# A change to a kernel

A Trainium2 kernel in Tile. Each change is traced through the code before it is run; then its result is given, and at the end why.

## The reference

~~~python
import math
import jax, jax.numpy as jnp
from jax import lax
import numpy as np
D_MODEL = 1024
BATCH = 1
SEQ = 1024
DEPTH = 1
N_META = 16
BLOCK_Q = 128
SB_HEADS = 8
SB_HEAD_DIM = 64
SB_WIDTH = SB_HEADS * SB_HEAD_DIM
DSA_HEADS = 8
DSA_HEAD_DIM = 64
DSA_WIDTH = DSA_HEADS * DSA_HEAD_DIM
IDX_HEADS = 8
IDX_DIM = 64
TOPK_MAX = 256
REL_BUCKETS = 32
REL_MAX_DIST = 128
LN_EPS = 1e-5
DEEPNORM_ALPHA = (2.0 * DEPTH) ** 0.25
DEEPNORM_BETA = (8.0 * DEPTH) ** -0.25
COLS = [SB_WIDTH, SB_WIDTH, SB_WIDTH, SB_WIDTH,
        DSA_WIDTH, DSA_HEAD_DIM, DSA_HEAD_DIM, DSA_WIDTH,
        IDX_HEADS * IDX_DIM, IDX_DIM, IDX_HEADS,
        D_MODEL, D_MODEL]
IN_COLS = sum(COLS)
kernel_name = "hybrid_stickbreak_dsa_gated"
def layer_norm(x, g, b):
    xf = x.astype(jnp.float32)
    mu = jnp.mean(xf, axis=-1, keepdims=True)
    var = jnp.mean(jnp.square(xf - mu), axis=-1, keepdims=True)
    return ((xf - mu) * lax.rsqrt(var + LN_EPS) * g.astype(jnp.float32) + b.astype(jnp.float32)).astype(x.dtype)
def rel_bucket(dist):
    max_exact = REL_BUCKETS // 2
    nf = jnp.maximum(dist, 1).astype(jnp.float32)
    large = max_exact + (jnp.log(nf / max_exact) / math.log(REL_MAX_DIST / max_exact)
                         * (REL_BUCKETS - max_exact)).astype(jnp.int32)
    large = jnp.minimum(large, REL_BUCKETS - 1)
    return jnp.where(dist < max_exact, dist, large)
def stick_breaking_block(q, k, v, q_pos):
    lk = k.shape[1]
    z = jnp.einsum('bqhd,bkhd->bhqk', q, k).astype(jnp.float32) * (SB_HEAD_DIM ** -0.5)
    mask = jnp.arange(lk)[None, :] < q_pos[:, None]
    log_beta = jax.nn.log_sigmoid(z)
    log_1m = jnp.where(mask, log_beta - z, 0.0)
    suffix = lax.cumsum(log_1m, axis=3, reverse=True) - log_1m
    a = jnp.where(mask, jnp.exp(log_beta + suffix), 0.0)
    return jnp.einsum('bhqk,bkhd->bqhd', a.astype(v.dtype), v)
def dsa_block(q, k, v, qi, ki, wi, q_pos, rel_bias, topk):
    lk = k.shape[1]
    s = jnp.einsum('bqhd,bkd->bqhk', qi, ki).astype(jnp.float32)
    score = jnp.einsum('bqhk,bqh->bqk', jax.nn.relu(s), wi.astype(jnp.float32))
    causal = jnp.arange(lk)[None, :] <= q_pos[:, None]
    score = jnp.where(causal[None], score, -jnp.inf)
    kb = min(topk, lk)
    _, idx = lax.top_k(score, kb)
    gather = jax.vmap(lambda a, i: a[i])
    k_sel = gather(k, idx)
    v_sel = gather(v, idx)
    logits = jnp.einsum('bqhd,bqkd->bqhk', q, k_sel).astype(jnp.float32) * (DSA_HEAD_DIM ** -0.5)
    dist = q_pos[None, :, None] - idx
    valid = dist >= 0
    bias = rel_bias[rel_bucket(jnp.maximum(dist, 0))].astype(jnp.float32)
    logits = logits + jnp.transpose(bias, (0, 1, 3, 2))
    logits = jnp.where(valid[:, :, None, :], logits, -1e30)
    p = jax.nn.softmax(logits, axis=-1)
    return jnp.einsum('bqhk,bqkd->bqhd', p.astype(v_sel.dtype), v_sel)
def hybrid_layer(h, w_in, b_gate, idx_kn_g, idx_kn_b, w_pa, w_pb, w_o, ln_g, ln_b, rel_bias, topk):
    bsz, t_len, _ = h.shape
    proj = h @ w_in
    offs = list(np.cumsum(COLS)[:-1])
    (q_a, k_a, v_a, z_a, q_b, k_b, v_b, z_b, qi, ki, wi, ga, gb) = jnp.split(proj, offs, axis=-1)
    q_a = q_a.reshape(bsz, t_len, SB_HEADS, SB_HEAD_DIM)
    k_a = k_a.reshape(bsz, t_len, SB_HEADS, SB_HEAD_DIM)
    v_a = v_a.reshape(bsz, t_len, SB_HEADS, SB_HEAD_DIM)
    q_b = q_b.reshape(bsz, t_len, DSA_HEADS, DSA_HEAD_DIM)
    qi = qi.reshape(bsz, t_len, IDX_HEADS, IDX_DIM)
    ki = layer_norm(ki, idx_kn_g, idx_kn_b)
    wi = wi * (IDX_HEADS ** -0.5 * IDX_DIM ** -0.5)
    gates = jax.nn.sigmoid(jnp.concatenate([ga, gb], axis=-1) + b_gate)
    g_a, g_b = gates[..., :D_MODEL], gates[..., D_MODEL:]
    pos = jnp.arange(t_len, dtype=jnp.int32)
    n_real = t_len - N_META
    bounds = [(0, N_META)] + [(N_META + i * BLOCK_Q, min(N_META + (i + 1) * BLOCK_Q, t_len))
                              for i in range((n_real + BLOCK_Q - 1) // BLOCK_Q)]
    outs_a, outs_b = [], []
    for (s0, e0) in bounds:
        qp = pos[s0:e0]
        outs_a.append(stick_breaking_block(q_a[:, s0:e0], k_a[:, :e0], v_a[:, :e0], qp))
        outs_b.append(dsa_block(q_b[:, s0:e0], k_b[:, :e0], v_b[:, :e0], qi[:, s0:e0],
                                ki[:, :e0], wi[:, s0:e0], qp, rel_bias, topk))
    y_a = jnp.concatenate(outs_a, axis=1).reshape(bsz, t_len, SB_WIDTH) * jax.nn.silu(z_a)
    y_b = jnp.concatenate(outs_b, axis=1).reshape(bsz, t_len, DSA_WIDTH) * jax.nn.silu(z_b)
    merged = g_a * (y_a @ w_pa) + g_b * (y_b @ w_pb)
    out = merged @ w_o
    return layer_norm(DEEPNORM_ALPHA * h + out, ln_g, ln_b)
def setup_inputs(seed: int = 0) -> dict:
    key = jax.random.key(seed)
    ks = jax.random.split(key, 16)
    f32 = jnp.float32
    n = lambda k, shape, s: (jax.random.normal(k, shape, f32) * s).astype(f32)
    return {
        "x": n(ks[0], (BATCH, SEQ, D_MODEL), 1.0),
        "meta_tokens": n(ks[1], (N_META, D_MODEL), 1.0),
        "ln_in_g": 1.0 + n(ks[2], (D_MODEL,), 0.02),
        "ln_in_b": n(ks[3], (D_MODEL,), 0.02),
        "rel_bias": n(ks[4], (REL_BUCKETS, DSA_HEADS), 0.5),
        "w_in": n(ks[5], (DEPTH, D_MODEL, IN_COLS), D_MODEL ** -0.5),
        "b_gate": n(ks[6], (DEPTH, 2 * D_MODEL), 0.02),
        "idx_kn_g": 1.0 + n(ks[7], (DEPTH, IDX_DIM), 0.02),
        "idx_kn_b": n(ks[8], (DEPTH, IDX_DIM), 0.02),
        "w_pa": n(ks[9], (DEPTH, SB_WIDTH, D_MODEL), SB_WIDTH ** -0.5 * DEEPNORM_BETA),
        "w_pb": n(ks[10], (DEPTH, DSA_WIDTH, D_MODEL), DSA_WIDTH ** -0.5 * DEEPNORM_BETA),
        "w_o": n(ks[11], (DEPTH, D_MODEL, D_MODEL), D_MODEL ** -0.5 * DEEPNORM_BETA),
        "ln_g": 1.0 + n(ks[12], (DEPTH, D_MODEL), 0.02),
        "ln_b": n(ks[13], (DEPTH, D_MODEL), 0.02),
    }
def reference(x, meta_tokens, ln_in_g, ln_in_b, rel_bias, w_in, b_gate, idx_kn_g, idx_kn_b,
              w_pa, w_pb, w_o, ln_g, ln_b):
    bsz, seq, d = x.shape
    topk = min(TOPK_MAX, seq // 4)
    meta = jnp.broadcast_to(meta_tokens[None].astype(x.dtype), (bsz, N_META, d))
    h = layer_norm(jnp.concatenate([meta, x], axis=1), ln_in_g, ln_in_b)
    for l in range(DEPTH):
        h = hybrid_layer(h, w_in[l], b_gate[l], idx_kn_g[l], idx_kn_b[l], w_pa[l], w_pb[l],
                         w_o[l], ln_g[l], ln_b[l], rel_bias, topk)
    return h[:, N_META:]
_drawn_inputs = setup_inputs
def setup_inputs(seed=0):
    import zlib
    import numpy as np
    out = dict(_drawn_inputs(seed))
    spreads = {}
    factors = {'meta_tokens': 8.0,
     'ln_in_g': 2.77,
     'ln_in_b': 2.962,
     'rel_bias': 8.0,
     'b_gate': 8.0,
     'idx_kn_g': 8.0,
     'idx_kn_b': 8.0,
     'w_pb': 4.227,
     'ln_g': 2.892,
     'ln_b': 2.747}
    for name, (base, spread) in spreads.items():
        noise = np.random.default_rng([zlib.crc32(name.encode()), seed]).standard_normal(out[name].shape)
        drawn = base * np.exp(spread * noise) if base else spread * noise
        out[name] = __import__('jax').numpy.asarray(drawn.astype(out[name].dtype))
    for name, factor in factors.items():
        out[name] = (out[name] * factor).astype(out[name].dtype)
    return out
~~~

## The kernel

This version passes the check below. Parts that the changes do not touch are left out, as marked.

~~~python
from contextlib import ExitStack
import concourse.bass as bass
import concourse.tile as tile
from concourse import mybir
from concourse._compat import with_exitstack
from concourse.masks import make_identity
F32 = mybir.dt.float32
F32R = mybir.dt.float32r
BF16 = mybir.dt.bfloat16
I32 = mybir.dt.int32
I16 = mybir.dt.int16
U16 = mybir.dt.uint16
AF = mybir.ActivationFunctionType
ALU = mybir.AluOpType
AX = mybir.AxisListType
PSUM = bass.MemoryType.PSUM
DRAM = bass.MemoryType.DRAM
D = 1024
KT = 8
NM = 16
S = 1024
T = S + NM
NB = 8
TOPK = 256
EPS = 1e-5
ALPHA = 2.0 ** 0.25
WI_SCALE = 8 ** -0.5 * 64 ** -0.5
FILL = -3.4028234663852886e38
BIG = 1e30
NBW = 400
NF = 127 + NBW
MM = 1.0 / 2400
TR = 0.107
HA = 0.3
HB = 0.15
HC = 0.9
HD = 0.6
HE = 1.0
HF = 0.7
HG = 0.6
WARM = 0
ACT_NORM = (3, 5, 7)
TK_END = 22
LAT_A = 0.0
LEAD_A = 2
LEAD_B = 2
LAT_B = 0.0
VA1 = 0.7
VB1 = 1.0
SA1 = 0.6
SB1 = 0.6
GATES_A = (1, 1, 1, 1)
GATES_B = (1, 1, 1, 3)
DSA0 = 0.0
Q_A, K_A, V_A, Z_A, Q_B, KV_B, Z_B, QI, KI, GA, GB = 0, 4, 8, 12, 16, 20, 21, 25, 29, 30, 38
N_WT = 46
def w_in_starts():
    st = [128 * i for i in range(25)]
    st += [3200 + 128 * i for i in range(4)]
    st += [3712]
    st += [3784 + 128 * i for i in range(16)]
    return st
def weave(*parts):
    live = [[g, max(total, 1e-6), a, b, 0.0] for g, total, a, b in parts]
    while live:
        p = min(live, key=lambda q: q[2] + (q[3] - q[2]) * q[4] / q[1])
        c = next(p[0], None)
        if c is None:
            live.remove(p)
        else:
            p[4] += c
def spread(total, own, want):
    lo, hi = 0.0, 1e3
    for _ in range(60):
        f = (lo + hi) / 2
        if sum(max(0.0, f * w - o) for o, w in zip(own, want)) < total:
            lo = f
        else:
            hi = f
    return [max(0.0, lo * w - o) for o, w in zip(own, want)]
class Feed:
    def __init__(self, gen):
        self.gen, self.owed = gen, 0.0
    def take(self, amount):
        self.owed += amount
        while self.owed > 1e-9:
            c = next(self.gen, None)
            if c is None:
                return
            self.owed -= c
            yield c
    def rest(self):
        yield from self.gen
def chain(*gens):
    for g in gens:
        yield from g
def alternate(*gens):
    gens = list(gens)
    while gens:
        for g in list(gens):
            c = next(g, None)
            if c is None:
                gens.remove(g)
            else:
                yield c
def run(gen):
    for _ in gen:
        pass
def key_chunks(j):
    lk = T - 128 * j
    k0 = 128 * j
    parts = {1040: [256, 512, 272], 912: [400, 512], 784: [272, 512], 656: [256, 400],
             528: [256, 272], 400: [400], 272: [272], 144: [144]}[lk]
    out = []
    for n in parts:
        if n < 256:
            out.append((k0 - (256 - n), 256, 256 - n))
        else:
            out.append((k0, n, 0))
        k0 += n
    return out
def off(j):
    return sum(T - 128 * i for i in range(j))
@with_exitstack
def layer_kernel(ctx: ExitStack, tc: tile.TileContext, x, meta, g_col, b_col, g_row, b_row, rel,
                 w_in, bgate, kn_g, kn_b, w_pa, w_pb, w_o, ln_g, ln_b, onehot, out):
    nc = tc.nc
    cst = ctx.enter_context(tc.tile_pool(name="cst", bufs=1))
    sb = ctx.enter_context(tc.tile_pool(name="sb", bufs=1))
    ps = ctx.enter_context(tc.tile_pool(name="ps", bufs=1, space=PSUM))
    dr = ctx.enter_context(tc.tile_pool(name="dr", bufs=1, space=DRAM))
    A, G, SY = nc.scalar, nc.gpsimd, nc.sync
    BUFS = dict(hT=8, wr=2, wh=3, wl=3, sm=4, sm2=9)
    pools = {}
    def open_pool(name, side="left", **bufs):
        pool = tc.tile_pool(name=name, bufs=1, reuse_waits="tile", side=side)
        p = pool.__enter__()
        for t, n in bufs.items():
            BUFS[t] = n
            pools[t] = p
        return pool, p
    def sbt(shape, dt, tag, name):
        return pools.get(tag, sb).tile(shape, dt, name=name, tag=tag, bufs=BUFS[tag])
    PSB = dict(pj=2, z=2, tr=3, pv=1)
    wk_pool, _ = open_pool("wk", sq=6, A=2, yt=1, gs=1)
    def after(ins, name):
        if name is not None:
            tc.add_manual_dep(ins.ins, name,
                              mybir.DependencyInfo(mybir.DependencyClass.NoSync, mybir.DependencyReason.DATA),
                              reason="program order")
    last_pe = [None]
    def pin(ins):
        after(ins, last_pe[0])
        last_pe[0] = ins.ins.name
    class Vector:
        mode, last = "free", None
        def __getattr__(self, op):
            def call(*args, **kw):
                ins = getattr(nc.vector, op)(*args, **kw)
                if self.mode != "free":
                    after(ins, self.last)
                if self.mode != "behind":
                    self.last = ins.ins.name
                return ins
            return call
    V = Vector()
    def mm(*args, **kw):
        pin(nc.tensor.matmul(*args, **kw))
    def tp(*args):
        pin(nc.tensor.transpose(*args))
    def pst(tag, name):
        return ps.tile([128, 512], F32, name=name, tag=tag, bufs=PSB[tag])
    def f(ap):
        return ap.bitcast(F32)
    ident = cst.tile([128, 128], F32, name="ident")
    make_identity(nc, ident)
    ident_h = cst.tile([128, 128], BF16, name="ident_h")
    V.tensor_copy(ident_h, ident)
    not_before = cst.tile([128, 128], BF16, name="not_before")
    V.memset(not_before, -30000.0)
    G.affine_select(not_before, not_before, [[-1, 128]], ALU.is_ge, 0.0, base=0, channel_multiplier=1)
    gc = cst.tile([128, KT], F32, name="gc")
    bc = cst.tile([128, KT], F32, name="bc")
    bg = cst.tile([128, 16], F32, name="bg")
    kg = cst.tile([128, 1], F32, name="kg")
    kb_ = cst.tile([128, 1], F32, name="kb_")
    tailm = cst.tile([128, 1], F32, name="tailm")
    st_all = cst.tile([128, NB + 1, 2], F32, name="st_all")
    eps = cst.tile([128, 1], F32, name="eps")
    V.memset(eps, EPS)
    def rstd_of(var):
        shape = list(var.shape)
        v, y, w = (sbt(shape, F32, "sm2", "v") for _ in range(3))
        A.activation(y, var, AF.Sqrt, bias=eps)
        V.tensor_scalar(v, var, EPS, None, op0=ALU.add)
        yield 0.3
        V.reciprocal(y, y)
        yield 0.2
        V.tensor_tensor(w, y, y, ALU.mult)
        yield 0.2
        V.tensor_tensor(w, w, v, ALU.mult)
        yield 0.2
        V.tensor_scalar(w, w, -0.5, 1.5, op0=ALU.mult, op1=ALU.add)
        yield 0.2
        V.tensor_tensor(var, y, w, ALU.mult)
        yield 0.2
    def rstd_col(var):
        y, w = (sbt([128, 1], F32, "sm2", "v") for _ in range(2))
        A.activation(y, var, AF.Sqrt, bias=eps)
        yield 0.3
        V.reciprocal(y, y)
        yield 0.2
        V.tensor_scalar(w, var, EPS, y, op0=ALU.add, op1=ALU.mult)
        yield 0.2
        V.tensor_scalar(w, w, y, -0.5, op0=ALU.mult, op1=ALU.mult)
        yield 0.2
        V.tensor_scalar(var, w, 1.5, y, op0=ALU.add, op1=ALU.mult)
        yield 0.2
    def moments(src, n, mv):
        s6 = sbt([128, 2, 6], F32, "sm", "s6")
        for hh in range(2):
            V.bn_stats(s6[:n, hh, :], src[:, 512 * hh:512 * hh + 512])
            yield 0.6
        V.bn_aggr(mv[:n], s6[:n])
        yield 0.1
    hT = [sbt([128, 2, T], F32R, "hT", f"hT{k}") for k in range(KT)]
    w0_pool, _ = open_pool("w0", side="right", wh0=6, wl0=6)
    def load_w(src, x=("", "")):
        out_ = []
        for i in range(2):
            raw = sbt([128, 512], F32, "wr", "wraw")
            SY.dma_start(raw, src[:, 512 * i:512 * i + 512])
            hi = sbt([128, 512], F32R, "wh" + x[i], "whi")
            lo = sbt([128, 512], F32R, "wl" + x[i], "wlo")
            A.activation(hi, raw, AF.Copy)
            G.tensor_tensor(lo, raw, f(hi), ALU.subtract)
            out_.append((hi, lo))
        return out_
    Q_CH = [(0, 0, 512), (1, 512, 512)]
    K_CH = [(0, 0, 348), (1, 348, 346), (2, 694, 346)]
    def product(w, p, o, c0, n):
        for k in range(KT):
            hi, lo = w[k // 4]
            wk = slice(128 * (k % 4), 128 * (k % 4) + 128)
            mm(p[:, o:o + n], hi[:, wk], hT[k][:, 0, c0:c0 + n], start=(k == 0), stop=False)
            mm(p[:, o:o + n], hi[:, wk], hT[k][:, 1, c0:c0 + n], start=False, stop=False)
            mm(p[:, o:o + n], lo[:, wk], hT[k][:, 0, c0:c0 + n], start=False, stop=(k == KT - 1))
            yield 3 * n * MM
    def projections(items, first=False):
        W, posts = {}, []
        if first:
            W[items[0][0]] = load_w(w_in[items[0][0]])
            yield 0.0
        for i, (wt, chunks, evac, post) in enumerate(items):
            left = [it[0] for it in items[i:]]
            if wt not in W:
                W[wt] = load_w(w_in[wt])
            if len({n_ for n_ in left if n_ in W}) < 2:
                for n_ in left:
                    if n_ not in W:
                        W[n_] = load_w(w_in[n_])
                        break
            for ci, c0, n in chunks:
                p = pst("pj", "pj")
                for k, cost in enumerate(product(W[wt], p, 0, c0, n)):
                    yield cost
                    while k >= 2 and posts:
                        c = next(posts[0], None)
                        if c is not None:
                            yield c
                            break
                        posts.pop(0)
                evac(ci, c0, n, p)
            if post:
                posts.append(post())
        for g in posts:
            yield from g
    SQ, SK, VS, SIL = {}, {}, {}, {}
    def q_item(wt, scale, key, chunks=Q_CH):
        def evac(ci, c0, n, p):
            a = sbt([128, 2, 512], F32R, "A", "aq")
            A.activation(a[:, 0], p, AF.Copy, scale=scale)
            V.scalar_tensor_tensor(a[:, 1], p, scale, f(a[:, 0]), op0=ALU.mult, op1=ALU.subtract)
            SQ[key, ci] = []
            for h in range(2):
                t = sbt([128, 2, 512], F32R, "sq", "sq")
                for o in (0, 64):
                    SY.dma_start(f(t[o:o + 64]), f(a[64 * h:64 * h + 64]))
                SQ[key, ci].append(t)
        return wt, chunks, evac, None
    def k_item(wt, key, rows, extra=None, post=None):
        def evac(ci, c0, n, p):
            if ci == 0:
                SK[key] = [sbt([128, T], F32R, "sk", "sk") for _ in rows]
            cs = slice(c0, c0 + n)
            for t, r in zip(SK[key], rows):
                A.activation(t[0:64, cs], p[r:r + 64, :n], AF.Copy)
                V.tensor_tensor(t[64:128, cs], p[r:r + 64, :n], f(t[0:64, cs]), ALU.subtract)
            if extra:
                extra(ci, c0, n, p)
        return wt, K_CH, evac, post
    def v_tiles(vt, rows, dsts, flips):
        ph, pl = [0 if not fl else 64 for fl in flips], [64 if not fl else 0 for fl in flips]
        for t0, nt in ((0, 4), (4, 4)):
            p = pst("tr", "vtr")
            for i in range(nt):
                tp(p[:, 128 * i:128 * i + 128], vt[:, 128 * (t0 + i):128 * (t0 + i) + 128], ident)
            p3 = p.rearrange("p (t d) -> p t d", t=4)
            for r, dst, a, b in zip(rows, dsts, ph, pl):
                A.activation(dst[:, t0:t0 + nt, a:a + 64], p3[:, :, r:r + 64], AF.Copy)
                V.tensor_tensor(dst[:, t0:t0 + nt, b:b + 64], p3[:, :, r:r + 64],
                                f(dst[:, t0:t0 + nt, a:a + 64]), ALU.subtract)
            yield 4 * TR
        p = pst("tr", "vtr")
        tp(p[:, 0:128], vt[:, T - 128:T], ident)
        for r, dst, a, b in zip(rows, dsts, ph, pl):
            A.activation(dst[:, 8, a:a + 64], p[:, r:r + 64], AF.Copy, scale=tailm)
            V.scalar_tensor_tensor(dst[:, 8, b:b + 64], p[:, r:r + 64], tailm, f(dst[:, 8, a:a + 64]),
                                   op0=ALU.mult, op1=ALU.subtract)
        yield TR
    def v_item(m):
        vt = []
        def evac(ci, c0, n, p):
            if ci == 0:
                vt.append(sbt([128, T], F32, "A", "kv"))
            A.activation(vt[0][:, c0:c0 + n], p[:, :n], AF.Copy)
        def post():
            VS[m] = [sbt([128, 9, 128], F32R, "vs", "vs") for _ in range(2)]
            yield from v_tiles(vt[0], (0, 64), VS[m], (False, True))
        return V_A + m, K_CH, evac, post
    def z_item(m):
        def evac(ci, c0, n, p):
            t = sbt([128, 512], F32, "sil", "sil")
            A.activation(t, p, AF.Sigmoid)
            V.tensor_tensor(t, p, t, ALU.mult)
            SIL[m, ci] = t
        return Z_A + m, Q_CH, evac, None
    g_d = dr.tile([16, 128, S], F32, name="g_d")
    n_gates = [0]
    def gate_item():
        n_ = n_gates[0]
        n_gates[0] += 1
        def evac(ci, c0, n, p):
            t = sbt([128, 512], F32, "gs", "gs")
            A.activation(t, p, AF.Identity, bias=bg[:, n_:n_ + 1])
            SY.dma_start(g_d[n_][:, c0:c0 + n], t)
        return GA + n_, Q_CH, evac, None
    def qk(j, c0, n, q2, sk, mask=None):
        p = pst("z", "z")
        qs = slice(128 * (j % 4), 128 * (j % 4) + 128)
        mm(p[:, :n], q2[:, 0, qs], sk[:, c0:c0 + n], start=True, stop=False)
        if mask is not None:
            mm(p[:, mask:mask + 128], ident_h, not_before, start=False, stop=False)
        mm(p[:, :n], q2[:, 1, qs], sk[:, c0:c0 + n], start=False, stop=True)
        return p
    def qk_cost(j):
        return sum(2 * n * MM for _, n, _ in key_chunks(j))
    VST = []
    vtb = []
    def kv_evac(ci, c0, n, p):
        if ci == 0:
            vtb.append(sbt([128, T], F32, "A", "vtb"))
            V.memset(vtb[0][0:64], 0.0)
        A.activation(vtb[0][64:128, c0:c0 + n], p[64:128, :n], AF.Copy)
    def kv_post():
        VST.append(sbt([128, 9, 128], F32R, "vs", "vst"))
        yield from v_tiles(vtb[0], (64,), (VST[0],), (False,))
    ki = {}
    wsc = cst.tile([128, NB, 8], F32, name="wsc")
    m9 = cst.tile([128, 9], F32, name="m9")
    v9 = cst.tile([128, 9], F32, name="v9")
    def ki_evac(ci, c0, n, p):
        if ci == 0:
            ki["t"] = sbt([128, T], F32, "A", "kv")
        A.activation(ki["t"][:, c0:c0 + n], p[:, :n], AF.Copy)
    def ki_norm():
        kt, kn = ki["t"], kip.tile([128, 9, 72], F32, name="kn")
        V.memset(kn[:, 8, :], 0.0)
        for t0, nt in ((0, 4), (4, 4)):
            p = pst("tr", "ktr")
            for i in range(nt):
                tp(p[:, 128 * i:128 * i + 128], kt[:, 128 * (t0 + i):128 * (t0 + i) + 128], ident)
            A.activation(kn[:, t0:t0 + nt, :], p.rearrange("p (t d) -> p t d", t=4)[:, :, 0:72], AF.Copy)
        p = pst("tr", "ktr")
        tp(p[:NM, 0:128], kt[:, S:T], ident)
        A.activation(kn[:NM, 8, :], p[:NM, 0:72], AF.Copy)
        yield 9 * TR
        V.tensor_scalar(wsc, kn[:, 0:NB, 64:72], WI_SCALE, None, op0=ALU.mult)
        kx = kip.tile([128, 9, 64], F32, name="kx")
        kq = kip.tile([128, 9, 64], F32, name="kq")
        V.tensor_reduce(m9, kn[:, :, 0:64], AX.X, ALU.add)
        V.tensor_scalar(m9, m9, 1.0 / 64, None, op0=ALU.mult)
        V.tensor_tensor(kx, kn[:, :, 0:64], m9[:, :, None].to_broadcast([128, 9, 64]), ALU.subtract)
        V.tensor_tensor(kq, kx, kx, ALU.mult)
        V.tensor_reduce(v9, kq, AX.X, ALU.add)
        V.tensor_scalar(v9, v9, 1.0 / 64, None, op0=ALU.mult)
        run(rstd_of(v9))
        ki["k2"] = kip.tile([128, 9, 2, 64], F32, name="k2")
        for i in range(2):
            V.tensor_tensor(ki["k2"][:, :, i, :], kx, v9[:, :, None].to_broadcast([128, 9, 64]), ALU.mult)
    def ki_stack():
        k2 = ki["k2"]
        kf = kip.tile([128, T], F32, name="kf")
        for t0, nt in ((0, 4), (4, 4), (8, 1)):
            p = pst("tr", "ktr")
            for i in range(nt):
                w = NM if t0 + i == 8 else 128
                tp(p[:, 128 * i:128 * i + w], k2[:w, t0 + i].rearrange("p a d -> p (a d)"), ident[:w, :w])
            w = NM if t0 == 8 else 512
            A.activation(kf[:, 128 * t0:128 * t0 + w], p[:, :w], AF.Identity, scale=kg, bias=kb_)
        kh = kip.tile([128, T], F32R, name="kh")
        V.tensor_copy(kh, kf)
        V.tensor_copy(ski[0:64], kf[0:64])
        V.tensor_tensor(ski[64:128], kf[64:128], f(kh[64:128]), ALU.subtract)
        yield 9 * TR
    Q0, Q1 = [Q_CH[0]], [Q_CH[1]]
    start = [q_item(QI, 1.0, "i0"), (KI, K_CH, ki_evac, None), gate_item()]
    g1 = gate_item()
    todo = [(g1[0], Q0, g1[2], ki_stack), (g1[0], Q1, g1[2], None)]
    todo += [q_item(QI + 1, 1.0, "i1"), q_item(QI + 2, 1.0, "i2"), q_item(QI + 3, 1.0, "i3")]
    def qkv(m):
        return [q_item(Q_A + m, 0.125, f"a{m}"), k_item(K_A + m, m, (0, 64)), v_item(m)]
    todo += qkv(0)
    for m in range(4):
        todo += [gate_item(), z_item(m)]
        if m < 3:
            todo += qkv(m + 1)
        else:
            todo += [q_item(Q_B, 0.125, "b0"), k_item(KV_B, "b", (0,), kv_evac, kv_post)]
        todo += [gate_item() for _ in range(GATES_A[m])]
    for m in range(4):
        if m < 3:
            todo += [q_item(Q_B + m + 1, 0.125, f"b{m + 1}")]
        todo += [gate_item() for _ in range(GATES_B[m])]
    assert n_gates[0] == 16
    pj = Feed(projections(todo, True))
    ln_pool, lnp = open_pool("ln", c=9, hf=4)
    xs = [sbt([128, D], F32, "c", "xt") for _ in range(NB)]
    mt = sbt([NM, D], F32, "c", "mt")
    mst = lnp.tile([128, 1, 2], F32, name="mst")
    def load_x(u, parts=1):
        for c0 in range(0, D, D // parts):
            SY.dma_start(xs[u][:, c0:c0 + D // parts], x[128 * u:128 * u + 128, c0:c0 + D // parts])
    def norm(u):
        mean, rstd = st_all[:, u, 0:1], st_all[:, u, 1:2]
        if u in ACT_NORM:
            nb = sbt([128, 1], F32, "sm2", "nb")
            V.scalar_tensor_tensor(nb, mean, -1.0, rstd, op0=ALU.mult, op1=ALU.mult)
            A.activation(xs[u], xs[u], AF.Identity, scale=rstd, bias=nb)
            yield 0.1
        else:
            for c in (0, 512):
                V.tensor_scalar(xs[u][:, c:c + 512], xs[u][:, c:c + 512], mean, rstd, op0=ALU.subtract, op1=ALU.mult)
                yield 0.4
    def prepare(*us):
        def mom(u):
            return moments(xs[u], 128, st_all[:, u, :])
        yield from mom(us[0])
        last = iter(())
        for a, b in zip(us, us[1:] + (None,)):
            yield from alternate(rstd_col(st_all[:, a, 1:2]), last, mom(b) if b else iter(()))
            last = norm(a)
        yield from last
    def to_hT(u0, nu):
        cols = slice(128 * u0, 128 * (u0 + nu))
        for k in range(KT):
            if nu == 4 or k % 2 == 0:
                p, o = pst("tr", "xtr"), 0
            else:
                o = 256
            for i in range(nu):
                tp(p[:, o + 128 * i:o + 128 * i + 128], xs[u0 + i][:, 128 * k:128 * k + 128], ident)
            hf = sbt([128, 128 * nu], F32, "hf", "hf")
            A.activation(hf, p[:, o:o + 128 * nu], AF.Identity, scale=gc[:, k:k + 1], bias=bc[:, k:k + 1])
            V.tensor_copy(hT[k][:, 0, cols], hf)
            (G if k % 2 else V).tensor_tensor(hT[k][:, 1, cols], hf, f(hT[k][:, 0, cols]), ALU.subtract)
            yield nu * TR
    load_x(0, 2)
    load_x(1)
    SY.dma_start(gc, g_col)
    SY.dma_start(bc, b_col)
    for u in range(2, 4):
        load_x(u)
    W0 = [load_w(w_in[it[0]], "00") for it in start]
    for u in range(4, 8):
        load_x(u)
    SY.dma_start(mt, meta)
    SY.dma_start(bg, bgate)
    SY.dma_start(kg, kn_g)
    SY.dma_start(kb_, kn_b)
    next(pj.gen)
    def mt_norm():
        V.memset(mst, 1.0)
        yield from moments(mt, NM, mst[:, 0])
        yield from rstd_col(mst[:, 0, 1:2])
        V.tensor_scalar(mt, mt, mst[:NM, 0, 0:1], mst[:NM, 0, 1:2], op0=ALU.subtract, op1=ALU.mult)
        yield 0.7
    p = pst("pv", "warm")
    for i in range(WARM):
        tp(p[:, 0:128], ident, ident)
    V.mode = "order"
    P0 = [pst(tag, "pj") for tag in ("pj", "z", "pj")]
    def first_part(i):
        for it, w, p in zip(start, W0, P0):
            yield from product(w, p, 256 * i, 256 * i, 256)
            if i == 1:
                it[2](0, 0, 512, p)
    def second_part(i):
        p = pst("pj", "pj")
        yield from product(W0[i], p, 0, 512, 512)
        start[i][2](1, 512, 512, p)
    def meta_hT():
        p = pst("tr", "mtr")
        for k in range(KT):
            tp(p[:, 16 * k:16 * k + 16], mt[:, 128 * k:128 * k + 128], ident[:NM, :NM])
        hm = lnp.tile([128, KT, NM], F32, name="hm")
        V.tensor_tensor(hm, p[:, 0:128].rearrange("p (k t) -> p k t", k=KT),
                        gc[:, :, None].to_broadcast([128, KT, NM]), ALU.mult)
        V.tensor_tensor(hm, hm, bc[:, :, None].to_broadcast([128, KT, NM]), ALU.add)
        for k in range(KT):
            G.tensor_copy(hT[k][:, 0, S:T], hm[:, k])
            G.tensor_tensor(hT[k][:, 1, S:T], hm[:, k], f(hT[k][:, 0, S:T]), ALU.subtract)
        yield 8 * TR
    qt = 256 * 24 * MM
    run(prepare(0, 1))
    weave((to_hT(0, 2), 16 * TR, 0, HA), (first_part(0), 3 * qt, HB, 1), (to_hT(2, 2), 16 * TR, HD, HE),
          (prepare(2, 3, 4, 5), 12, 0, HC))
    weave((first_part(1), 3 * qt, 0, 1), (to_hT(4, 4), 32 * TR, HF, 1), (prepare(6, 7), 6, 0, HG))
    weave((second_part(0), 2 * qt, 0, 1), (chain(mt_norm(), meta_hT()), 4, 0, 1))
    V.memset(tailm, 1.0)
    G.affine_select(tailm, tailm, [[0, 1]], ALU.is_ge, 0.0, base=-112, channel_multiplier=1)
    relt = cst.tile([32, 8], F32, name="relt")
    oh = lnp.tile([32, NF], F32, name="oh")
    fd = dr.tile([128, 8, NF], F32, name="fd")
    rb = lnp.tile([8, NF], F32, name="rb")
    fd0 = dr.tile([8, NF], F32, name="fd0")
    V.mode = "free"
    SY.dma_start(relt, rel)
    SY.dma_start(oh, onehot)
    for c0, n in ((0, 512), (512, NF - 512)):
        p = pst("tr", "rbp")
        mm(p[:8, :n], relt, oh[:, c0:c0 + n], start=True, stop=True)
        A.activation(rb[:, c0:c0 + n], p[:8, :n], AF.Copy)
    SY.dma_start(fd0, rb)
    SY.dma_start(fd, fd0[None, :, :].to_broadcast([128, 8, NF]))
    ln_pool.__exit__(None, None, None)
    att_pool, attp = open_pool("att", scr=1)
    mk_all = attp.tile([128, off(NB)], BF16, name="mk_all")
    idx_pool, idxp = open_pool("idx", r=3)
    ski = idxp.tile([128, T], F32R, name="ski")
    sc = idxp.tile([128, off(NB)], F32, name="sc")
    sc_d = dr.tile([128, off(NB)], F32, name="sc_d")
    ki_pool, kip = open_pool("ki")
    def ki_rest():
        for c0, n in ((512, 256), (768, 272)):
            p = pst("z", "pj")
            yield from product(W0[1], p, 0, c0, n)
            ki_evac(1, c0, n, p)
    run(ki_rest())
    weave((ki_norm(), 9 * TR, 0.2, 1), (second_part(2), 2 * qt, 0, 1))
    run(pj.take(1024 * 24 * MM + 9 * TR))
    ki_pool.__exit__(None, None, None)
    w0_pool.__exit__(None, None, None)
    kv_pool, _ = open_pool("kv", side="right", sk=3, vs=3)
    def score_of(j):
        return sc[:, off(j):off(j) + T - 128 * j]
    first = [True] * NB
    def idx_scores(m, c):
        for h in range(2):
            for j in range(4 * c, 4 * c + 4):
                s = score_of(j)
                w = wsc[:, j, 2 * m + h:2 * m + h + 1]
                for c0, n, sk in key_chunks(j):
# ... lines 574 to 578 left out
                    if first[j]:
                        V.tensor_scalar(d, r[:, :n - sk], w, 0.0, op0=ALU.mult, op1=ALU.add)
                    else:
                        V.scalar_tensor_tensor(d, r[:, :n - sk], w, d, op0=ALU.mult, op1=ALU.add)
                    yield 2 * n * MM
                first[j] = False
    fill = (512 * 8 + 1040 / 2) * 24 * MM
    weave((chain(*[idx_scores(m, c) for m in range(4) for c in range(2)]), 8 * sum(map(qk_cost, range(NB))), 0, 1),
          (pj.take(fill), fill, 0, 1))
    NK = NB - 1
    SM = [128, NK]
    cnt = cst.tile(SM, F32, name="cnt")
    hit = cst.tile(SM, F32, name="hit")
    sgn = cst.tile(SM, F32, name="sgn")
    ofs = cst.tile(SM, F32, name="ofs")
    lofs = cst.tile(SM, F32, name="lofs")
    need = cst.tile(SM, F32, name="need")
    cand = cst.tile(SM, F32, name="cand")
    top = cst.tile(SM, F32, name="top")
    rowm = cst.tile(SM, I32, name="rowm")
    thr = cst.tile(SM, I32, name="thr")
    thl = cst.tile(SM, I32, name="thl")
    xk = mk_all.bitcast(I16)
    yk = mk_all.bitcast(U16)
    def span(j):
        return slice(off(j), off(j) + T - 128 * j)
    def width(j):
        return T - 128 * j
    def count(src, col, j):
        scr = sbt([128, T], BF16, "scr", "scr")
        V.tensor_scalar(scr[:, :width(j)], src, col[:, j:j + 1], 0.0, op0=ALU.is_ge, op1=ALU.add,
                        accum_out=cnt[:, j:j + 1])
    zero7 = cst.tile(SM, F32, name="zero7")
# ... lines 612 to 623 left out
    V.tensor_scalar(need, need, float(TOPK), None, op0=ALU.add)
# ... lines 625 to 629 left out
    def step(keys, b):
        for j in range(NK):
            count(keys[:, span(j)], cand, j)
            yield 1
        V.tensor_tensor(hit, cnt, need, ALU.is_ge)
        V.scalar_tensor_tensor(cand, hit, float(1 << b), cand, op0=ALU.mult, op1=ALU.add)
        V.tensor_scalar(cand, cand, -(2.0 ** (b - 1) if b else 1.0), None, op0=ALU.add)
    def low_halves():
        V.tensor_copy(top, cand)
        V.tensor_scalar(cand, cand, 1.0, None, op0=ALU.add)
        for j in range(NK):
            count(xk[:, span(j)], cand, j)
            yield 1
        V.tensor_tensor(need, need, cnt, ALU.subtract)
        for j in range(NK):
            st = sbt([128, T], F32, "se", "st")
# ... lines 646 to 653 left out
    def causal_mask(s):
        G.affine_select(s[:, 0:128], s[:, 0:128], [[1, 128]], ALU.is_ge, -BIG, base=0, channel_multiplier=-1)
# ... lines 656 to 682 left out
        V.scalar_tensor_tensor(thr, thr, 16, thl, op0=ALU.logical_shift_left, op1=ALU.bitwise_or)
# ... lines 684 to 689 left out
    TOPK_OPS = 33 * NK + 3 * NK
    def behind(gen):
        while True:
            V.mode = "behind"
            c = next(gen, None)
            V.mode = "free"
            if c is None:
                return
            yield c
    tk = Feed(behind(topk()))
    stk_pool, stkp = open_pool("stk", at=3, atl=3, ba=1, bb=1, sil=2, ys=2, se=1, c0=1, c1=1, c2=1, c3=1)
    ya_d = dr.tile([4, 128, S], F32, name="ya_d")
    at0 = stkp.tile([128, 3, 128], F32R, name="at0")
    V.tensor_scalar(at0[:, 2], ident, 0.0, None, op0=ALU.mult)
    CT = {}
    def stick_scores(m, h, pr):
        w0 = T - 256 * pr
        ct = CT[m, h, pr] = sbt([128, 2 * w0 - 128], F32, f"c{pr}", "ct")
        for bi in range(2):
            j, cb, w = 2 * pr + bi, bi * w0, w0 - 128 * bi
            bt = sbt([128, T - 128 * bi], F32, "bb" if bi else "ba", "bt")
            for ci, (c0, n, s) in enumerate(key_chunks(j)):
                z = qk(j, c0, n, SQ[f"a{m}", pr // 2][h], SK[m][h], s if ci == 0 else None)
                o = c0 + s - 128 * j
                A.activation(bt[:, o:o + n - s], z[:, s:n], AF.Sigmoid, scale=-1.0)
                A.activation(ct[:, cb + o:cb + o + n - s], z[:, s:n], AF.Sigmoid)
                yield 2 * n * MM
            V.tensor_tensor_scan(bt[:, :w], bt[:, :w], bt[:, :w], 1.0, ALU.mult, ALU.min)
            G.tensor_tensor(ct[:, cb + 1:cb + w], ct[:, cb + 1:cb + w], bt[:, :w - 1], ALU.mult)
    def evac_at(p, n):
        hi = sbt([128, 512], F32R, "at", "athi")
        lo = sbt([128, 512], F32R, "atl", "atlo")
        A.activation(hi[:, :n], p[:, :n], AF.Copy)
        V.tensor_tensor(lo[:, :n], p[:, :n], f(hi[:, :n]), ALU.subtract)
        return hi, lo
    def weigh(pv, groups, lat, lead):
        todo = []
        for i in range(len(groups) + lead + 1):
            if i < len(groups):
                c, hl = groups[i]()
                todo.append(hl)
                yield c + (lat if i == 1 else 0)
            for d in range(2):
                g = i - lead - d
                if not 0 <= g < len(groups):
                    continue
                for n_, (v, a) in enumerate(todo[g][d]):
                    mm(pv[:, 0:256], v, a, start=(g, d, n_) == (0, 0, 0),
                       stop=(d == 1 and g == len(groups) - 1 and n_ == len(todo[g][d]) - 1))
                yield len(todo[g][d]) * TR
    YS = {}
    def stick_values(m, h, pr):
        j0, w0, c = 2 * pr, T - 256 * pr, pr // 2
        ct, v = CT.pop((m, h, pr)), VS[m][h]
        slots = list(range(j0 + 1, 9))
        pv = pst("pv", "pv")
        def turn(s0):
            p = pst("tr", "atr")
            for i in range(2):
                kt_ = slots[s0 + i]
                ka = T - 128 if kt_ == 8 else 128 * kt_
                for bi in range(2):
                    o = bi * w0 + ka - 128 * (j0 + bi)
                    tp(p[:, 256 * i + 128 * bi:256 * i + 128 * bi + 128], ct[:, o:o + 128], ident)
            return evac_at(p, 512)
        def first():
            p = pst("tr", "atr")
            tp(p[:, 0:128], ct[:, 0:128], ident)
            A.activation(at0[:, 0], p[:, 0:128], AF.Copy)
            V.tensor_tensor(at0[:, 1], p[:, 0:128], f(at0[:, 0]), ALU.subtract)
            az = [bass.AP(tensor=at0.tensor, offset=at0.offset + 128 * i, ap=[[384, 128], [128 * (2 - i), 2], [1, 128]])
                  for i in range(2)]
            return TR, [[(v[:, j0, :], az[i])] for i in range(2)]
        def rest(s0):
            hl = turn(s0)
            return 4 * TR, [[(v[:, slots[s0 + i], :], t[:, 256 * i:256 * i + 256]) for i in range(2)] for t in hl]
        yield from weigh(pv, [first] + [lambda s0=s0: rest(s0) for s0 in range(0, len(slots), 2)], LAT_A, LEAD_A)
        if (m, c) not in YS:
            YS[m, c] = sbt([128, 512], F32, "ys", "ys")
# ... lines 769 to 776 left out
    def stick_cost(pr):
        return sum(qk_cost(2 * pr + i) for i in range(2)), TR * (3 + 4 * (8 - 2 * pr))
    units = [(m, h, pr) for m in range(4) for h in range(2) for pr in range(4)]
    run(pj.take(1040 * 36 * MM))
    fill = 1040 * 24 * MM + 9 * TR
    weave((stick_scores(*units[0]), stick_cost(0)[0], 0, 0.6), (pj.take(fill), fill, 0, 1))
    def stick_busy(i):
        a, b = units[i][2], units[(i + 1) % len(units)][2]
        return 0.6 * (4 - a) + 0.5 + 2.08 * (T - 256 * b - 64) / 1000 + 2.0
    spare = [max(0.5, 12.0 - stick_busy(i)) for i in range(TK_END)] + [0.0] * (len(units) - TK_END)
    for i, u in enumerate(units):
        rows = 1024 * (3 + GATES_A[u[0]]) + (2080 if u[0] < 3 else 1040)
        total = (rows * 24 * MM + 9 * TR) + 2 * sum(sum(stick_cost(pr)) for pr in range(4))
        vc = stick_cost(u[2])[1]
        parts = [(stick_values(*u), vc + LAT_A, 0, VA1)]
        sc_ = 0
        if i + 1 < len(units):
            sc_ = stick_cost(units[i + 1][2])[0]
            parts.insert(0, (stick_scores(*units[i + 1]), sc_, 0, SA1))
        fill = max(0.0, total / 8 - vc - sc_)
        n_tk = (TOPK_OPS + 1) * spare[i] / sum(spare)
        weave(*parts, (pj.take(fill), fill, 0, 1), (tk.take(n_tk), n_tk, 0, 1))
    run(tk.rest())
    stk_pool.__exit__(None, None, None)
    dsa_pool, dsap = open_pool("dsa", at=3, atl=3, c=4, nbt=2, mb=4, mx=6, yb=1)
    yb_d = dr.tile([4, 128, S], F32, name="yb_d")
    LT, NBT, YB = {}, {}, {}
    def dsa_scores(m, j):
# ... lines 805 to 813 left out
        L = []
        for h in range(2):
            lt = sbt([128, T], F32, "c", "lt")
            for ci, (c0, n, s) in enumerate(chunks):
# ... lines 818 to 820 left out
                if ci == 0:
                    mb = sbt([128, NBW], F32, "mb", "mb")
                    G.tensor_tensor(mb[:, :n], mk[:, :n], NBT[m][:, h, :n], ALU.add)
                    add, init = mb[:, :n], 3e38
                else:
                    add, init = mk[:, o:o + n], mxs[:, h, ci - 1:ci]
                V.tensor_tensor_reduce(lt[:, o:o + n], z[:, s:s + n], add, -1.0, init, ALU.add, ALU.min,
                                       mxs[:, h, ci:ci + 1])
                yield cost
            A.activation(lt[:, :w], lt[:, :w], AF.Exp, scale=-1.0, bias=mxs[:, h, len(chunks) - 1:len(chunks)],
                         accum_out=sm[:, h:h + 1])
            L.append(lt)
        V.reciprocal(sm, sm)
        LT[m, j] = L, sm
    def dsa_values(m, j):
        L, sm = LT.pop((m, j))
        slots = list(range(j, 9))
        pairs = [slots[i:i + 2] for i in range(0, len(slots), 2)]
        pv = pst("pv", "pv")
        def turn(sl):
            p = pst("tr", "ptr")
            for i, kt_ in enumerate(sl):
                o = (T - 128 if kt_ == 8 else 128 * kt_) - 128 * j
                for h in range(2):
                    tp(p[:, 256 * i + 128 * h:256 * i + 128 * h + 128], L[h][:, o:o + 128], ident)
            return evac_at(p, 256 * len(sl))
        def group(sl):
            hl = turn(sl)
            return 2 * TR * len(sl), [[(VST[0][:, kt_, :], t[:, 256 * i:256 * i + 256]) for i, kt_ in enumerate(sl)]
                                      for t in hl]
        yield from weigh(pv, [lambda sl=sl: group(sl) for sl in pairs], LAT_B, LEAD_B)
        for h in range(2):
            mm(pv[64 * h:64 * h + 64, 256:384], sm[:, h:h + 1].to_broadcast([128, 64]), ident, start=True, stop=True)
        yield 4 * TR
        if m not in YB:
            YB[m] = sbt([128, S], F32, "yb", "ybt")
# ... lines 857 to 864 left out
    def dsa_cost(j):
        return 2 * qk_cost(j), TR * (4 * (9 - j) + 4)
    units = [(m, j) for m in range(4) for j in range(NB - 1, -1, -1)]
    AHEAD = 1
    for u in units[:AHEAD]:
        weave((dsa_scores(*u), 1, 0, 1))
    def dsa_busy(j, nxt):
        return 0.65 * (9 - j) / 2 + 0.7 + sum(2 * (0.12 + n / 960) for _, n, _ in key_chunks(nxt)) + DSA0
    for i, u in enumerate(units):
# ... lines 874 to 880 left out
        sc_ = 0
        if i + AHEAD < len(units):
            sc_ = dsa_cost(units[i + AHEAD][1])[0]
            parts.insert(0, (dsa_scores(*units[i + AHEAD]), sc_, 0, SB1))
        fill = fills[NB - 1 - u[1]]
        weave(*parts, (pj.take(fill), fill, 0, 1))
    run(pj.rest())
    dsa_pool.__exit__(None, None, None)
    att_pool.__exit__(None, None, None)
    kv_pool.__exit__(None, None, None)
    wk_pool.__exit__(None, None, None)
    tl_pool, _ = open_pool("tl", gt=5, wh1=1, wl1=1, wo=4, rw=2, x0=1)
    zb_pool, _ = open_pool("zb", side="right", yb_=4)
    ya_pool, _ = open_pool("yap", ya_=4)
    yah, ybh = [], []
    def load_ya(m):
        t = sbt([128, 2, S], F32R, "ya_", "ya")
        for c in range(2):
            cs = slice(512 * c, 512 * c + 512)
            yr = sbt([128, 512], F32, "gt", "yr")
            SY.dma_start(yr, ya_d[m][:, cs])
            A.activation(t[:, 0, cs], yr, AF.Copy)
            V.tensor_tensor(t[:, 1, cs], yr, f(t[:, 0, cs]), ALU.subtract)
        yah.append(t)
    def zb_item(m):
        def evac(ci, c0, n, p):
# ... lines 907 to 915 left out
            A.activation(t[:, 0, cs], gt, AF.Copy)
            V.tensor_tensor(t[:, 1, cs], gt, f(t[:, 0, cs]), ALU.subtract)
            if ci == 0:
                load_ya(m)
        return Z_B + m, Q_CH, evac, None
    run(projections([zb_item(m) for m in range(4)]))
    def branch(w, i, yh, c, tag):
        p = pst(tag, "br")
        cs = slice(512 * c, 512 * c + 512)
        hi, lo = w[i]
        for k in range(4):
            wk = slice(128 * k, 128 * k + 128)
            mm(p, hi[:, wk], yh[k][:, 0, cs], start=(k == 0), stop=False)
            mm(p, hi[:, wk], yh[k][:, 1, cs], start=False, stop=False)
            mm(p, lo[:, wk], yh[k][:, 0, cs], start=False, stop=(k == 3))
        return p
    def load_gate(n_, c):
        t = sbt([128, 512], F32, "gt", "gt")
        SY.dma_start(t, g_d[n_][:, 512 * c:512 * c + 512])
        A.activation(t, t, AF.Sigmoid)
        return t
    def load_wo(k, tag):
        t = sbt([128, 2, S], F32R, tag, "wo")
        for h_ in range(2):
            ws = slice(512 * h_, 512 * h_ + 512)
            raw = sbt([128, 512], F32, "wr" if k in (0, 1, 2, 3, 7) else "gt", "wraw")
            SY.dma_start(raw, w_o[k][:, ws])
            A.activation(t[:, 0, ws], raw, AF.Copy)
            V.tensor_tensor(t[:, 1, ws], raw, f(t[:, 0, ws]), ALU.subtract)
        return t
    def row_bc(src, tag, name):
        t = sbt([128, D], F32, tag, name)
        SY.dma_start(t, bass.AP(tensor=src.tensor, offset=src.offset, ap=[[0, 128], [1, D]]))
        return t
    agr = row_bc(g_row, "rw", "agr")
    abr = row_bc(b_row, "rw", "abr")
    def residual(u, tag):
        xr = sbt([128, D], F32, tag, "xr")
        SY.dma_start(xr, x[128 * u:128 * u + 128, :])
        E = G if u % 2 else V
        V.tensor_scalar(xr, xr, st_all[:, u, 0:1], st_all[:, u, 1:2], op0=ALU.subtract, op1=ALU.mult)
        E.tensor_tensor(xr, xr, agr, ALU.mult)
        E.tensor_tensor(xr, xr, abr, ALU.add)
        return xr
# ... lines 960 to 962 left out
    AH = 1
# ... lines 964 to 993 left out
    def out_part(u, c0, n, p, ks):
        us = slice(128 * u, 128 * u + 128)
        cs = slice(c0, c0 + n)
        for k in ks:
            mm(p[:, :n], M[k][:, 0, us], wo[k][:, 0, cs], start=(k == 0), stop=False)
            mm(p[:, :n], M[k][:, 0, us], wo[k][:, 1, cs], start=False, stop=False)
            mm(p[:, :n], M[k][:, 1, us], wo[k][:, 0, cs], start=False, stop=(k == KT - 1))
# ... lines 1001 to 1004 left out
        for ci, (c0, n) in enumerate(cuts):
# ... lines 1006 to 1032 left out
def _arrays(inputs):
# ... lines 1034 to 1038 left out
    def br(v):
        v = v[0].reshape(4, 128, 4, 2, 128)
        return v.transpose(2, 1, 3, 0, 4).reshape(4, 128, 1024)
# ... lines 1042 to 1051 left out
    return {
# ... lines 1053 to 1056 left out
        "kn_g": np.tile(a["idx_kn_g"][0], 2).reshape(128, 1), "kn_b": np.tile(a["idx_kn_b"][0], 2).reshape(128, 1),
# ... lines 1058 to 1060 left out
def kernel(**inputs):
# ... lines 1062 to 1066 left out
    for name, v in _arrays(inputs).items():
        v = np.ascontiguousarray(v)
        arrays[f"in_{name}_dram"] = v
        args.append(nc.dram_tensor(f"in_{name}_dram", v.shape, mybir.dt.from_np(v.dtype), kind="ExternalInput").ap())
    args.append(nc.dram_tensor("out_0_dram", (S, D), F32, kind="ExternalOutput").ap())
# ... lines 1072 to 1076 left out
~~~

## The check

Each version is built for the chip and then run in the instruction-level simulator with its race detector on. The run must end, and the outputs must be finite and agree with the reference within bounds. A version can fail by a data race, a semaphore race, a deadlock, NaN or inf, wrong values, a read of memory that it has not written, or a refusal by the build. The simulator fills memory that was never written with NaN and refuses most reads of bytes that still belong to an earlier tile. Tile gives a tile its slot at its first write; tiles of one tag take their slots in the order in which the code first writes them, while other ready work may be reordered; a deadlock over slots is found when the kernel is built.

## Change 1, to the kernel above

~~~diff
--- before.py
+++ after.py
@@ -31,9 +31,9 @@
 NF = 127 + NBW
 MM = 1.0 / 2400
 TR = 0.107
-HA = 0.3
-HB = 0.15
-HC = 0.9
+PA = 2.5
+PB = 8.0
+HB = 0.2
 HD = 0.6
 HE = 1.0
 HF = 0.7
@@ -228,7 +228,7 @@
     def load_w(src, x=("", "")):
         out_ = []
         for i in range(2):
-            raw = sbt([128, 512], F32, "wr", "wraw")
+            raw = sbt([128, 512], F32, "wr0" if x[0] == "0" else "wr", "wraw")
             SY.dma_start(raw, src[:, 512 * i:512 * i + 512])
             hi = sbt([128, 512], F32R, "wh" + x[i], "whi")
             lo = sbt([128, 512], F32R, "wl" + x[i], "wlo")
@@ -434,7 +434,7 @@
         todo += [gate_item() for _ in range(GATES_B[m])]
     assert n_gates[0] == 16
     pj = Feed(projections(todo, True))
-    ln_pool, lnp = open_pool("ln", c=9, hf=4)
+    ln_pool, lnp = open_pool("ln", c=9, hf=4, wr0=6)
     xs = [sbt([128, D], F32, "c", "xt") for _ in range(NB)]
     mt = sbt([NM, D], F32, "c", "mt")
     mst = lnp.tile([128, 1, 2], F32, name="mst")
@@ -461,11 +461,11 @@
             yield from alternate(rstd_col(st_all[:, a, 1:2]), last, mom(b) if b else iter(()))
             last = norm(a)
         yield from last
-    def to_hT(u0, nu):
+    def to_hT(u0, nu, tags=("tr",)):
         cols = slice(128 * u0, 128 * (u0 + nu))
         for k in range(KT):
             if nu == 4 or k % 2 == 0:
-                p, o = pst("tr", "xtr"), 0
+                p, o = pst(tags[k // 2 % len(tags)], "xtr"), 0
             else:
                 o = 256
             for i in range(nu):
@@ -523,9 +523,10 @@
         yield 8 * TR
     qt = 256 * 24 * MM
     run(prepare(0, 1))
-    weave((to_hT(0, 2), 16 * TR, 0, HA), (first_part(0), 3 * qt, HB, 1), (to_hT(2, 2), 16 * TR, HD, HE),
-          (prepare(2, 3, 4, 5), 12, 0, HC))
-    weave((first_part(1), 3 * qt, 0, 1), (to_hT(4, 4), 32 * TR, HF, 1), (prepare(6, 7), 6, 0, HG))
+    prep = Feed(prepare(2, 3, 4, 5, 6, 7))
+    weave((to_hT(0, 2, ("tr", "tr", "tr", "z")), 16 * TR, 0, 1), (prep.take(PA), PA, 0, 1))
+    weave((first_part(0), 3 * qt, 0, 1), (to_hT(2, 2), 16 * TR, HD, HE), (prep.take(PB), PB, HB, 1))
+    weave((first_part(1), 3 * qt, 0, 1), (to_hT(4, 4), 32 * TR, HF, 1), (prep.take(99), 17 - PA - PB, 0, HG))
     weave((second_part(0), 2 * qt, 0, 1), (chain(mt_norm(), meta_hT()), 4, 0, 1))
     V.memset(tailm, 1.0)
     G.affine_select(tailm, tailm, [[0, 1]], ALU.is_ge, 0.0, base=-112, channel_multiplier=1)
~~~

### Trace

1. Hunks in order.
 - Constants: `HA`, `HC` go; `PA = 2.5`, `PB = 8.0` arrive; `HB` becomes 0.2. These set trace order.
 - `load_w`: the raw tile takes tag `wr0` when `x[0] == "0"`.
 - `open_pool("ln", ..., wr0=6)`: six more 2048-byte slots.
 - `to_hT(u0, nu, tags=("tr",))`: the PSUM tag comes from `tags[k // 2 % len(tags)]`.
 - Weaves: `prepare(2, 3, 4, 5, 6, 7)` becomes a `Feed` spread over three weaves. `to_hT(0, 2, ("tr", "tr", "tr", "z"))` gets its own weave before `first_part(0)`.

2. Is any name dangling? `HA` and `HC` were read only in the replaced weave. `BUFS["wr0"]` is set by `open_pool` before `W0 = [load_w(w_in[it[0]], "00") for it in start]`. The default `x=("", "")` still yields `wr`. Three items of two raws give six tiles in six slots, so nothing recycles; each raw is written by its DMA before `A.activation(hi, raw, AF.Copy)`. This closes.

3. Does `ln` still fit? Bytes per partition while it is open, every `cst` tile counted:
 - `cst` about 2176.
 - `sb`: hT 66560, wr 4096, wh and wl 12288, sm 384, sm2 576, in all 83904.
 - `wk`: sq 24576, A 8320, gs 2048, plus yt.
 - `w0`: 24576.
 - `ln`: c 36864, hf 8192, mst 32, oh 2112, rb 2112, hm 512, wr0 12288, in all 62112.

 The sum is 207712 + yt. The Trainium skill's SBUF page gives about 208 KiB usable, 212992 bytes. The yt line is left out, but the unchanged stick phase bounds it. There `cst`, `sb` and `wk` (121024 + yt) stand with `att` 11552, `kv` 26304 and `stk` 52928, or 211808 + yt. (With `idx` still open that would be 241056, beyond the memory, so `idx` is closed by then.) The new peak lies 4096 bytes under that one. Closed by the sum.

4. PSUM: tags pj 2, z 2, tr 3, pv 1 make eight banks. In `to_hT(0, 2, ...)`, k = 0,1 / 2,3 / 4,5 use `tr` and k = 6,7 use `z`. The `z` tile is written first and takes one slot; `P0[1]` takes the other at its first matmul in the next weave. The transposed tile is freed by its two `A.activation(hf, ...)` reads, so the later `z` tiles of `ki_rest` can follow. `P0[0]` and `P0[2]` hold both `pj` slots until their evacuations, before `second_part`. No slot cycle appears.

5. Does `first_part(0)` read finished `hT` columns 0:256? A weave returns only when every part is exhausted, so `to_hT(0, 2)` is fully traced first. Likewise `first_part(1)` follows `to_hT(2, 2)`, and `second_part` follows `to_hT(4, 4)`. Closed by `while live`.

6. Is each `xs[u]` normalised in trace before `to_hT` transposes it? Normalisation is in place, and Tile derives dependencies from trace order, so a transpose traced first reads the raw tile. Costs of `prep`:
 - mom(2): 0.6, 0.6, 0.1.
 - a=2: rstd(2) 0.3 and four 0.2, alternating with mom(3) 0.6, 0.6, 0.1; total 2.4.
 - a=3: rstd(3), norm(2) 0.4 + 0.4, mom(4); total 3.2.
 - a=4: rstd(4) first, then norm(3) 0.1, then mom(5); total 2.5.

 First weave, `take(2.5)`: 0.6, 0.6, 0.1, 0.3, 0.6, 0.2 leave 0.1 owed, so one more 0.6 is drawn. Consumed 3.0, owed −0.5.

7. Second weave: `prep.take(PB)` has 7.5 to spend, at position 0.2 + 0.8·c/8. `to_hT(2, 2)` waits at `HD = 0.6`.
 - Rest of a=2: 0.2, 0.1, 0.2, 0.2, so c = 0.7.
 - a=3: 0.3, 0.4, 0.6, 0.2, 0.4, 0.6, 0.2, 0.1, 0.2, 0.2, so c = 3.9. norm(2) is done; the position is 0.59.
 - As 0.59 is below 0.6, `prep` goes again: the first step of rstd(4), 0.3, so c = 4.2 and position 0.62.
 - norm(3) is the next `prep` step and has not been traced.

 Now `to_hT` at 0.60 is ahead of `prep` at 0.62. `first_part` may go while it is at or below 0.60, but `prep` cannot be the minimum before `to_hT` moves. So k = 0 of `to_hT(2, 2)` is traced: `tp(p[:, o + 128 * i:...], xs[u0 + i][:, 128 * k:...], ident)` for i = 0, 1 reads `xs[2]` and `xs[3]`, columns 0:128. `to_hT` moves to 0.65, and only then does norm(3) at 0.62 emit `A.activation(xs[u], xs[u], AF.Identity, scale=rstd, bias=nb)`.

8. Could the scheduler repair the order? The activation writes `xs[3]` after the traced transpose reads it; that is a write-after-read edge, so the transpose keeps the raw bytes. The order is fixed, and there is no race. `hT[0]` columns 384:512 hold gc·x + bc instead of the normalised value, for 128 channels of 128 tokens. k = 1 follows at 0.65, after norm(3) at 0.62, so it is right.

9. How large is the error? `x` is drawn at unit spread, so row means are near 0.03 and row spreads a few percent from 1; with `ln_in_g` scaled by 2.77 the wrong entries are off by around 0.1. That enters q, k, v, the index scores and the gates of tokens 384..511 (368 and up in the output numbering does not apply, since `hT` stores the x rows first). It also enters the keys that later tokens read, and a shifted index score can change which keys pass the top-256 cut. `residual` renormalises `x` itself, so the skip path is right. The values stay finite.

10. Third weave: the second spends c = 7.7 (6.4 to the end of a=4, then 0.3, 0.4, 0.6), leaving 6.4 of 17.1. `take(99)` runs at 0.6·c/6.5, at most 0.59, ahead of `HF = 0.7`. All of norm(4)..norm(7) precede `to_hT(4, 4)`. This one closes.

11. Weighing: build, space, PSUM and slots show no fault. The certain fault is the transpose of `xs[3]`, block 0, before its normalisation, on every schedule. Its effect is modest in size; the projections are carried in hi and lo halves, which suggests close bounds, though the bound itself is not printed. The forecast is finite, wrong values, with some chance that the bound admits them.

Verdict before the run: it gives wrong values (chance of passing: 14 in 100).

### Result

The version gave wrong values.

~~~text
output 0 (1, 1024, 1024): relative error 6.753e-02 (under 2e-2 is asked for); farthest at (0, 587, 739): 5.377338409423828 for -3.988316774368286
~~~

## Trying a fix

Step 7 found it: `to_hT(2, 2)` transposes raw `xs[3]`. The relative error 6.753e-02 over 2e-2 fits. Row 587 is likely column 1023 − 587 = 436, inside 384..511, if left-out lines reverse the tokens. A repair must start that transpose after position 0.62.

~~~diff
--- before.py
+++ after.py
@@ -35,5 +35,5 @@
 PB = 8.0
 HB = 0.2
-HD = 0.6
+HD = 0.7
 HE = 1.0
 HF = 0.7
~~~

`prep` reaches 0.62 and traces norm(3) there, moving to 0.63, while `to_hT(2, 2)` now waits at 0.70; all eight of its blocks then read normalised `xs[2]` and `xs[3]`. The third weave is unchanged: `prep` ends by 0.59, before `HF`. No tile, tag or byte count changes. The remaining risk is a slot cycle in the altered order or a second value error near the bound; neither appears in the printed lines. Chance of passing: 93 in 100.

The patched version passed the check.

The pass confirms that tracing norm(3) before the transpose removes the error; the patched version was not run on a chip. The patch cures the fault by tracing `to_hT(2, 2)` later against `first_part(0)` and `prep`; the order still rests on these constants. "must start that transpose after position 0.62" is too strong: making norm(3) due earlier, through `HB`, would also serve. The reversed tokens in the cause are inferred, since the lines of `_arrays` that would reverse them are left out.

## Why change 1 failed

The deciding rule comes from the code and Tile's documented tracking: dependencies follow the order in which instructions are traced, and `norm` works in place on `xs[u]`.

Before the change norm(3) was due at 0.9·7.2/12 = 0.54, below 0.6. A chip would transpose the same un-normalised block, since the program itself orders it so.

The trace in hindsight. Step 7 decided it, and its costs and positions recount correctly, as does the third weave of step 10.

Step 9 is false in "of tokens 384..511". `key_chunks` runs from 128·j up to T with the meta rows last, and `not_before` masks columns at or below the query, so x is stored in reverse. Columns 384:512 are likely output tokens 512..639. The reversal itself would be in `_arrays`, whose lines for it are left out.

Step 9's figure of about 0.1 per entry was not carried through to the output. Step 11's "modest in size" was a guess that did not hold: the relative error is over three times the bound, and the worst element is off by 9.4. The patched version passes with the same tiles and slots, which agrees with step 11 that build, space and PSUM show no fault.

To carry over. When a change to weave constants or cost budgets moves generators that share tiles in place, compute the position at which each writer is due and compare it with the reader's start, including the order within an alternating round.
